# A change to a kernel

A Trainium2 kernel in raw Bass. Each change is traced through the code before it is run; then its result is given, and at the end why.

## The inputs

From the reference program:

~~~python
D_MODEL = 1024
BATCH = 1
SEQ = 256
DEPTH = 2
HEAD_DIM = 64
MEM_DIM = D_MODEL // 4
MEM_HEADS = MEM_DIM // HEAD_DIM
MEM_LEN = 256
FOX_DIM = D_MODEL - MEM_DIM
FOX_HEADS = FOX_DIM // HEAD_DIM
CONV_DIM = D_MODEL - MEM_DIM
CONV_WIDTH = 31
Q_BLOCK = 128
D_FF = ((8 * D_MODEL // 3 + 127) // 128) * 128
N_EXPERTS = 8
TOP_K = 2
EXPERT_FF = 7 * D_MODEL // 2
EXPERT_BLOCK = 128
N_FOX = (DEPTH + 1) // 2
N_CONV = DEPTH // 2
EPS = 1e-6
NEG_INF = -1e30
DEPTH_2 = 1
CHUNK = 64
N_DIFF_HEADS = 4
N_SB_HEADS = 8
DIFF_WIDTH = N_DIFF_HEADS * 2 * HEAD_DIM
SB_WIDTH = N_SB_HEADS * HEAD_DIM
MIX_WIDTH = DIFF_WIDTH + SB_WIDTH
IN_WIDTH = 3 * MIX_WIDTH
D_FF_2 = 4 * D_MODEL
ROPE_THETA = 10000.0
NORM_EPS = 1e-6
N_MOD = 6
_drawn_inputs = setup_inputs
def setup_inputs(seed=0):
    out = dict(first_inputs(seed))
    for name, value in second_inputs(seed + 1).items():
        if name != "x":
            out[name + "_2"] = value
    return out
def setup_inputs(seed=0):
    import zlib
    import numpy as np
    out = dict(_drawn_inputs(seed))
    spreads = {}
    factors = {'norm_mix': 3.631,
     'norm_mem': 8.0,
     'g_mq': 8.0,
     'g_mk': 8.0,
     'fox_g_q': 8.0,
     'fox_g_k': 7.895,
     'conv_b_in': 3.987,
     'conv_dw_b': 3.052,
     'conv_ln_g': 4.541,
     'conv_ln_b': 5.178,
     'ada_b_2': 3.416,
     'mix_norm_g_2': 8.0,
     'lambda_q1_2': 8.0,
     'lambda_k1_2': 8.0,
     'lambda_k2_2': 8.0,
     'diff_subln_g_2': 158.892,
     'ffn_norm_g_2': 18.603,
     'final_norm_g_2': 23.795}
    for name, (base, spread) in spreads.items():
        noise = np.random.default_rng([zlib.crc32(name.encode()), seed]).standard_normal(out[name].shape)
        drawn = base * np.exp(spread * noise) if base else spread * noise
        out[name] = __import__('jax').numpy.asarray(drawn.astype(out[name].dtype))
    for name, factor in factors.items():
        out[name] = (out[name] * factor).astype(out[name].dtype)
    return out
~~~

## The kernel

This version passes the check below. Parts that the changes do not touch are left out, as marked.

~~~python
from contextlib import ExitStack
import numpy as np
import concourse.bass as bass
from concourse import mybir
F32 = mybir.dt.float32
F32R = mybir.dt.float32r
I32 = mybir.dt.int32
U32 = mybir.dt.uint32
ALU = mybir.AluOpType
ACT = mybir.ActivationFunctionType
AX_X = mybir.AxisListType.X
P = 128
D = 1024
KT = D // P
T = 256
TT = T // P
HD = 64
FOX_HEADS = 12
MEM_HEADS = 4
FOX = FOX_HEADS * HD
MEM = MEM_HEADS * HD
CONV = 768
CT = CONV // P
TAPS = 31
# ... lines 25 to 44 left out
    return max(n for n, (chunk, _) in enumerate(order) if chunk == c) + 1
# ... lines 46 to 53 left out
MAXBLK = E + EXTRA
FF2 = 4096
EPS = 1e-6
NEG = -1e30
# ... lines 58 to 63 stand in the diff
C_EPS = 3 * P
C_ROT = C_EPS + 1
C_SUF = C_ROT + P
C_TRI = C_SUF + P
# ... lines 68 to 107 left out
V_MIX, V_MEM, V_FFN = 0, 16, 32
V_CB, V_DWB, V_LNG, V_LNB = 48, 60, 66, 72
# ... lines 110 to 112 left out
V_TAP = V_ADA + 48
V_BF = V_TAP + TAPS * CT
V_WF = V_BF + FOX_HEADS
V_RT = V_WF + KT * FOX_HEADS
V_END = V_RT + KT * E
# ... lines 118 to 140 left out
UNITS_A = (["mk0", "mv0", "mq0"] + [f"{w}{j}" for j in range(3) for w in ("fq", "fk", "fv")]
# ... lines 142 to 148 left out
SPLIT = [name for name in UNITS if not name.startswith("ada")]
POS = {name: p for p, name in enumerate(SPLIT)}
# ... lines 151 to 157 left out
U0 = len(UNITS_A)
POS0 = len([name for name in UNITS_A if name in POS])
MOE_ORDER = [(name[0], int(name[1:]), half) for name in ffn_order(MOE_CH, ("g", "u"), "d") for half in range(2)]
# ... lines 161 to 167 left out
        self.fills, self.drains, self.at = [0] * 8, [0] * 8, {}
    def add(self, name, bank, own_signal=False, own_drain=False):
        assert name not in self.at, name
        self.at[name] = (bank, self.fills[bank] + 1, self.drains[bank])
        if not own_drain:
            self.drains[bank] += 1
        if not own_signal:
            self.fills[bank] += 1
def build(nc, x_dram, mem_dram, c_dram, cst_dram, cols_dram, main_dram, moe_dram, out):
    ctx = ExitStack()
    with ctx:
        def sb(name, shape, dt=F32):
            return ctx.enter_context(nc.sbuf_tensor(name, shape, dt))
        sems = {}
        def sem(name):
            if name not in sems:
                sems[name] = ctx.enter_context(nc.semaphore(name))
            return sems[name]
        raw = sb("raw", [P, RAW, UW])
        wh = sb("wh", [P, SPL, UW], F32R)
        wl = sb("wl", [P, SPL, UW], F32R)
        xh = sb("xh", [P, KT, T], F32R)
        xl = sb("xl", [P, KT, T], F32R)
        ah = sb("ah", [P, 2, 512], F32R)
        al = sb("al", [P, 2, 512], F32R)
        hT = sb("hT", [P, KT, T])
        big = sb("big", [P, 8192])
        sqz = sb("sqz", [P, 2048])
        cst = sb("cst", [P, C_END])
        cols = sb("cols", [P, V_END])
        att_p = sb("att_p", [P, 3, 512])
        att_pT = sb("att_pT", [P, 2, 512])
        rn = sb("rn", [P, T])
        rn_mem = sb("rn_mem", [P, T])
        lsf = sb("lsf", [P, 2, TT, FOX_HEADS])
# ... lines 203 to 209 left out
        lam = sb("lam", [P, 8])
# ... lines 211 to 215 left out
        plan_f = sb("plan_f", [P, 16, 16])
        kidx = sb("kidx", [P, 2, TT], U32)
        yidx = sb("yidx", [P, 2, TT], U32)
        kept = sb("kept", [P, 2, TT])
        gkept = sb("gkept", [P, 2, TT])
# ... lines 221 to 226 stand in the diff
        ln_mark = sb("ln_mark", [P, 1])
        marks = sb("marks", [P, 4])
        lt8 = sb("lt8", [P, E, E + 1])
# ... lines 230 to 235 left out
        def cc(at, n=P):
            return cst[:, at:at + n]
        ident, headones, ones, rot = cc(C_ID), cc(C_HEAD), cc(C_ONES), cc(C_ROT)
        sufx, tri, eps = cc(C_SUF), cc(C_TRI), cc(C_EPS, 1)
        def flat(t):
            return t[:, :, :].rearrange("p a b -> p (a b)")
        def view(at, a, b, base=None):
# ... lines 243 to 245 left out
        vv = view(6144, TT, 1024)
        mem0 = view(0, KT, T)
        x_sq = big[:, 6144:8192]
# ... lines 249 to 252 left out
        mem1 = view(3328, KT, T)
# ... lines 254 to 270 left out
        normed = view(0, KT, T, sqz)
        negc = rn[0:FOX_HEADS, :]
        GATES = 5
        def gate(h):
            at = 3 * P * (h % GATES)
            return sqz[:, at:at + 3 * P]
        xgh = flat(xh)[:, 0:KT * CAP].rearrange("p (a b) -> p a b", a=KT)
# ... lines 278 to 284 stand in the diff
        rope_sin = sqz[:, 1536:2048].rearrange("p (a b) -> p a b", a=2)
        att_flat = flat(att_p)
        sb_m = att_flat[:, 0:768].rearrange("p (a b) -> p a b", a=2)
        sb_a = att_flat[:, 768:1536].rearrange("p (a b) -> p a b", a=2)
        def pair_of(t, j):
            return t[:, 2 * j:2 * j + 2, :].rearrange("p a b -> p (a b)")
# ... lines 291 to 294 left out
        y_rows = nc.dram_tensor("y_rows", (MAXBLK + 1, P, D), F32).ap()
        gate_rows = nc.dram_tensor("gate_rows", (FOX_HEADS, 3 * P), F32).ap()
        x_by_row = x_rows.rearrange("a p f -> (a p) f")
        y_by_row = y_rows.rearrange("a p f -> (a p) f")
        S = Sessions()
        def product(name, b):
            S.add(name, b, own_signal=True)
# ... lines 302 to 313 stand in the diff
            S.add(f"qsum{k}", 3)
            S.add(f"qrms{k}", 3)
        maps = []
        def add_maps(kinds):
            first = len(maps)
            maps.extend(kinds)
            return range(first, len(maps))
# ... lines 321 to 443 left out
        def bank(name):
            return ps[:, S.at[name][0], :]
        def claim(pe, name):
            b, _, k = S.at[name]
            if k:
                pe.wait_ge(sem(f"drained{b}"), k)
        def wait_filled(eng, name):
            b, k, _ = S.at[name]
            eng.wait_ge(sem(f"filled{b}"), k)
        def wait_drained(eng, name):
            b, _, k = S.at[name]
            eng.wait_ge(sem(f"drained{b}"), k + 1)
        def filled(name):
            return sem(f"filled{S.at[name][0]}")
        def drained(name):
            return sem(f"drained{S.at[name][0]}")
# ... lines 460 to 462 left out
        def squares_in(eng, k, j):
# ... lines 464 to 466 left out
            else:
                eng.wait_ge(sem("norm_sq"), 4 * k + j + 1)
        def past_moe(count, nb):
            return count if nb is None else nb * MOE_UNITS + count
        def wait_done(eng, name, nb=None):
            eng.wait_ge(sem("unit_done"), past_moe(POS[name] + 1, nb))
        def wait_loaded(eng, n, nb=None):
# ... lines 474 to 480 stand in the diff
        def wait_hi(eng, name, k=KT - 1):
            eng.wait_ge(sem("norm_hi"), KT * SPLIT_STREAM[name] + k + 1)
        POOL_TILES = {"mem0": 0, "x": 0, "ffn0": 0, "mem1": KT, "mix1": 0, "mix2": 0, "ffn2": 0}
        def wait_lo(eng, name, k=None):
            before = list(POOL_TILES)[:SPLIT_STREAM[name]]
            by_pool, mine = sum(POOL_TILES[b] for b in before), POOL_TILES[name]
            if mine and (k is None or k < mine):
                eng.wait_ge(sem("norm_lo_pool"), by_pool + (mine if k is None else k + 1))
            if mine < KT and (k is None or k >= mine):
                eng.wait_ge(sem("norm_lo_dve"), KT * len(before) - by_pool + (KT if k is None else k + 1) - mine)
        block = ctx.enter_context(nc.Block())
        @block.sync
        def _(sp):
            def load(n, nb=None):
                if n >= RAW:
                    before = UNITS[n - RAW]
                    if before not in POS:
                        sp.wait_ge(sem("ada_done"), int(before[3:]) + 1)
                    elif n >= U0 + RAW or n < U0:
                        sp.wait_ge(sem("lo_ready"), past_moe(POS[before] + 1, nb))
                    else:
                        sp.wait_ge(sem("lo_ready"), past_moe(POS0 + n - U0 - RAW + 1, nb))
                src = main_dram[n:n + 1, :, :].rearrange("a p f -> p (a f)")
                sp.dma_start(raw[:, n % RAW, :], src).then_inc(sem(f"ring_loaded{n % RAW}"), 16)
            def load_expert(j, e):
# ... lines 506 to 516 stand in the diff
                sp.dma_start(x_rows.rearrange("a p f -> p a f"),
# ... lines 518 to 524 stand in the diff
                if n == 2:
                    sp.dma_start(cst[:, C_ROT:C_END], cst_dram[:, C_ROT:C_END]).then_inc(sem("ld_cst_rest"), 16)
            for j in range(MOE_UNITS):
                sp.wait_ge(sem("lo_ready"), POS0 + j - RAW + 1)
                load_expert(j, slice(0, 1))
                if j == 20:
                    sp.wait_ge(sem("x_scattered"), 16 * 2 * TT)
                    sp.dma_start(x_blk, x_rows[1:2, :, :].rearrange("a p f -> p (a f)")).then_inc(sem("x_loaded"), 16)
            sp.wait_ge(sem("moe_plan"), 2)
# ... lines 534 to 538 left out
                    sp.wait_ge(sem("lo_ready"), i * MOE_UNITS + POS0 + MOE_UNITS + j - RAW + 1)
# ... lines 540 to 551 left out
            for k in range(0, KT, 2):
                wait_raw(sp, "final", k + 1)
                sp.dma_start(out[:, T * k:T * (k + 2)], sqz[:, T * k:T * (k + 2)]).then_inc(sem("stored"), 16)
            sp.wait_ge(sem("stored"), 16 * KT // 2)
        @block.gpsimd
        def _(pool):
            def zero_keys(keys, name):
                pool.memset(keys[:, :, :], 0.0).then_inc(sem(name), 1)
            def subtract_hi(name, src=normed):
                for k in range(POOL_TILES[name]):
                    wait_hi(pool, name, k)
                    pool.tensor_tensor(xl[:, k, :], src[:, k, :], xh[:, k, :].bitcast(F32),
                                       ALU.subtract).then_inc(sem("norm_lo_pool"), 1)
# ... lines 565 to 571 stand in the diff
            def mask_gate(h):
                pool.wait_ge(sem(f"gate_loaded{h % GATES}"), 16 * (h // GATES + 1))
                for at in (0, 2 * P):
                    pool.tensor_tensor(gate(h)[:, at:at + P], gate(h)[:, at:at + P], cc(C_FOXM),
# ... lines 576 to 677 left out
        def _(act):
# ... lines 679 to 682 left out
                act.wait_ge(sem("act_step"), step[0])
            def split_hi(p, nb=None):
                n = NUMBER[SPLIT[p]]
                wait_loaded(act, n, nb)
# ... lines 687 to 692 stand in the diff
                    return
                if nb is None and p >= POS0:
                    wait_loaded(act, U0 + p - POS0)
                    wait_done(act, name)
                    act.activation(wh[:, p % SPL, :], raw[:, (U0 + p - POS0) % RAW, :],
                                   ACT.Copy).then_inc(sem("hi_ready"), 1)
                else:
                    split_hi(p, nb)
            def square(src, dst, j):
                act.activation(dst[:, 512 * j:512 * j + 512], pair_of(src, j), ACT.Square).then_inc(sem("norm_sq"), 1)
            def norm_sd(k, scale):
                wait_filled(act, f"nsum{k}")
                act.activation(scale[:, :], bank(f"nsum{k}")[:, 0:T], ACT.Sqrt, scale=1.0 / D,
                               bias=eps).then_inc(drained(f"nsum{k}"), 1)
            def norm_sd_by_token(k):
                wait_filled(act, f"nsum{k}")
                act.activation(rcol[:, :], bank(f"nsum{k}")[:, 0:TT], ACT.Sqrt, scale=1.0 / D,
                               bias=eps).then_inc(drained(f"nsum{k}"), 1)
            def warm(func):
                n = warmed[0]
                warmed[0] += 1
                act.activation(warm_out[:, n:n + 1], ones[:, 0:1], func)
            warmed = [0]
            def norm_hi(name, src=normed):
# ... lines 717 to 722 stand in the diff
                    act.activation(xh[:, k, :], normed[:, k, :], ACT.Identity,
                                   bias=mod[:, at + k:at + k + 1]).then_inc(sem("norm_hi"), 1)
            def qk_square(k):
                name = QK_UNITS[k]
                wait_done(act, name)
                if k >= 2:
                    wait_filled(act, f"qsum{k - 2}")
                act.activation(qk_squares(k), bank(name).rearrange("p (a b) -> p a b", a=2),
                               ACT.Square).then_inc(sem("qk_sq"), 1)
            def qk_sd(k):
# ... lines 733 to 770 stand in the diff
            link(act.activation(lsf[:, 1, :, :], lsf[:, 1, :, :], ACT.Exp))
            act.activation(lsf[:, 1, :, :], lsf[:, 1, :, :], ACT.Ln, bias=1.0).then_inc(sem("fox_log1p"), 1)
            def fox_step(i):
                n = len(fox_maps)
                if 0 <= i - T_LAG < n:
# ... lines 776 to 780 left out
                    act.activation(att_pT[:, a % 2, 0:w], bank(f"pT{a}")[:, 0:w], ACT.Copy).then_inc(drained(f"pT{a}"), 1)
                if i < n:
# ... lines 783 to 785 left out
                    for t, (lo, hi) in enumerate(((0, w0), (w0, w1))):
                        act.activation(att_p[:, a % 3, lo:hi], att_p[:, a % 3, lo:hi], ACT.Exp,
                                       bias=nmx[:, a % 3, t:t + 1],
                                       accum_out=ssum[:, a % 3, t:t + 1]).then_inc(sem("att_exp"), 1)
                if i > PV_LAG and (i - PV_LAG) % 2 == 1:
                    g = (i - PV_LAG) // 2
                    act.wait_ge(sem("att_pv"), 2 * (g + 1))
                    act.activation(fox_out(g)[0], fox_pv(g), ACT.Copy).then_inc(sem("mix_hi"), 1)
            def slot(h):
                u = h // 2
                if h % 2 == 0:
                    if FOX_UNITS[u - 1] in QK_UNITS:
                        qk_sd(QK_UNITS.index(FOX_UNITS[u - 1]))
                else:
                    name = FOX_UNITS[u]
                    if name in QK_UNITS:
# ... lines 802 to 815 stand in the diff
                if h in FOX_STEP:
                    fox_step(FOX_STEP[h])
            for h in range(5, 2 * len(FOX_UNITS)):
# ... lines 819 to 821 left out
            def attention(rng, meanwhile=None, before=None):
                n, a0 = len(rng), rng[0]
                for i in range(n + PV_LAG + 1):
                    if before:
                        before(i)
                    if i < n:
# ... lines 828 to 830 left out
                        for t, (lo, hi) in enumerate(((0, w0), (w0, w1))):
                            act.activation(att_p[:, a % 3, lo:hi], att_p[:, a % 3, lo:hi], ACT.Exp,
                                           bias=nmx[:, a % 3, t:t + 1],
# ... lines 834 to 893 left out
            def diagonals(first, last):
                for n in range(first, last):
# ... lines 896 to 899 left out
                    act.activation(diag[:, n % DIAG_RING, :], ident, ACT.Copy,
                                   scale=cols[:, at:at + 1]).then_inc(sem("diag_ready"), 1)
            for n, name in enumerate(CI_ORDER):
# ... lines 903 to 908 left out
                for t in range(2):
                    c = 2 * j + t
                    if j < 3:
                        ins = act.activation(abuf[:, c, :], bank(name)[:, T * t:T * t + T], ACT.Identity,
                                             bias=cols[:, V_CB + c:V_CB + c + 1])
                    else:
                        ins = act.activation(glu_gate[:, t, :], bank(name)[:, T * t:T * t + T], ACT.Sigmoid,
                                             bias=cols[:, V_CB + c:V_CB + c + 1])
# ... lines 917 to 966 left out
                               scale=cols[:, V_FFN + 8 + k:V_FFN + 9 + k]).then_inc(sem("norm_raw"), 1)
# ... lines 968 to 987 left out
                    act.activation(wh[:, p % SPL, :], raw[:, n % RAW, :], ACT.Copy).then_inc(sem("hi_ready"), 1)
# ... lines 989 to 1083 left out
            def sub_sd(q):
                wait_filled(act, f"sub{q}")
                act.activation(sub_c[:, q, :], bank(f"sub{q}")[:, 0:TT], ACT.Sqrt, scale=1.0 / P,
                               bias=eps).then_inc(drained(f"sub{q}"), 1)
# ... lines 1088 to 1129 left out
            for j in range(4):
                wait_drained(act, f"down2_{j}")
                square(hT, sqz, j)
            norm_sd_by_token(7)
        @block.tensor
        def _(pe):
            mm = nc.tensor.matmul
            def exact(out_, left, right, start, stop, **kw):
                (lh, ll), (rh, rl) = left, right
# ... lines 1139 to 1146 stand in the diff
                claim(pe, name)
# ... lines 1148 to 1160 stand in the diff
                    ins = mm(bank(f"nsum{k}")[:, t:t + 1], src[:, at:at + P], ones[:, 0:1], start=(c == first and t == 0),
                             stop=(c == last), skip_group_check=True)
                return ins
            def norm_sum_by_token(k, idle):
                claim(pe, f"nsum{k}")
# ... lines 1166 to 1170 left out
                ins.then_inc(filled(f"nsum{k}"), 1)
# ... lines 1172 to 1180 left out
            def head_sum(k):
                pe.wait_ge(sem("qk_sq"), k + 1)
                claim(pe, f"qsum{k}")
                for a in range(2):
                    for t in range(TT):
                        at = 4 * a + 2 * t
                        ins = mm(bank(f"qsum{k}")[:, at:at + 2], qk_squares(k)[:, a, P * t:P * t + P],
                                 headones[:, 0:P:HD], start=True, stop=True, skip_group_check=True)
                ins.then_inc(filled(f"qsum{k}"), 1)
            def head_spread(k):
                pe.wait_ge(sem("qk_rms"), k + 1)
                claim(pe, f"qrms{k}")
                for a in range(2):
                    for t in range(TT):
                        at, to = 4 * a + 2 * t, T * a + P * t
# ... lines 1196 to 1206 stand in the diff
                    ins = exact(bank(name)[:, T * t:T * t + T], (h[:, k, c], l[:, k, c]), (xh[:, k, :], xl[:, k, :]),
                                k == 0 and (t == 0 or not ready), k == KT - 1, skip_group_check=bool(ready))
                    if half_done and not ready and (t, k) == (0, KT - 1):
                        half_done()
# ... lines 1211 to 1233 stand in the diff
                        claim(pe, f"{acc}{j}")
                h, l = weights(name, 2, nb)
                pe.wait_ge(sem("hid_lo"), count)
                a = [t[:, c % 2, :].rearrange("p (k n) -> p k n", k=2) for t in (ah, al)]
                for o in range(KT):
                    for k in range(2):
                        n = slice(P * o, P * o + P)
# ... lines 1241 to 1245 left out
                ins.then_inc(sem("unit_done"), 1)
            def keep_running(name, n):
                claim(pe, name)
                for _ in range(n):
# ... lines 1250 to 1276 stand in the diff
                    a = i
                    m, s = maps[a], bank(f"sc{a}")
                    if i == 0:
                        for name in ("mk0", "mq0"):
# ... lines 1281 to 1288 left out
                    ins.then_inc(filled(f"sc{a}"), 1)
# ... lines 1290 to 1548 left out
                    pe.wait_ge(sem("lo_ready"), i * MOE_UNITS + p + 1)
# ... lines 1550 to 1726 left out
        def _(dve):
# ... lines 1728 to 1733 left out
            def stt(out_, in0, scalar, in1, op0, op1):
                return V.scalar_tensor_tensor(out=out_, in0=in0, scalar=scalar, in1=in1, op0=op0, op1=op1)
            def col(at):
                return cols[:, at:at + 1]
            def rest(out_, whole, leading):
                return V.tensor_tensor(out_, whole, leading.bitcast(F32), ALU.subtract)
            def split_lo(p, nb=None):
                n = NUMBER[SPLIT[p]]
                dve.wait_ge(sem("hi_ready"), past_moe(p + 1, nb))
                rest(wl[:, p % SPL, :], raw[:, n % RAW, :], wh[:, p % SPL, :]).then_inc(sem("lo_ready"), 1)
            def split_after(name, nb=None):
                p = POS[name] + SPL
                if p >= len(SPLIT):
                    return
                if nb is None and p >= POS0:
                    dve.wait_ge(sem("hi_ready"), p + 1)
                    rest(wl[:, p % SPL, :], raw[:, (U0 + p - POS0) % RAW, :],
# ... lines 1751 to 1756 stand in the diff
                wait_drained(dve, f"nsum{k}")
                link(V.reciprocal(scale[:, :], scale[:, :]))
            def root_by_token(k):
                wait_drained(dve, f"nsum{k}")
                V.reciprocal(rcol[:, :], rcol[:, :]).then_inc(sem("rms"), 1)
# ... lines 1762 to 1765 left out
            def norm_raw(src, gain, scale, dst=normed):
                for k in range(KT):
                    stt(dst[:, k, :], src[:, k, :], gain[:, k:k + 1], scale, ALU.mult,
                        ALU.mult).then_inc(sem("norm_raw"), 1)
            def norm_lo(name, src=normed):
                for k in range(POOL_TILES[name], KT):
                    wait_hi(dve, name, k)
                    rest(xl[:, k, :], src[:, k, :], xh[:, k, :]).then_inc(sem("norm_lo_dve"), 1)
            def norm_split(name, src, gain, scale, dst=normed):
                for k in range(KT + 2):
                    if k < KT:
                        stt(dst[:, k, :], src[:, k, :], gain[:, k:k + 1], scale, ALU.mult,
                            ALU.mult).then_inc(sem("norm_raw"), 1)
                    if k >= 2:
                        wait_hi(dve, name, k - 2)
                        rest(xl[:, k - 2, :], dst[:, k - 2, :], xh[:, k - 2, :]).then_inc(sem("norm_lo_dve"), 1)
            def norm_shifted(name, gain, scale, at):
                for k in range(KT + 2):
                    if k < KT:
                        stt(normed[:, k, :], hT[:, k, :], gain[:, k:k + 1], scale, ALU.mult,
                            ALU.mult).then_inc(sem("norm_raw"), 1)
                    if k >= 2:
                        t = k - 2
                        wait_hi(dve, name, t)
                        stt(xl[:, t, :], normed[:, t, :], mod[:, at + t:at + t + 1], xh[:, t, :].bitcast(F32), ALU.add,
                            ALU.subtract).then_inc(sem("norm_lo_dve"), 1)
            def head_root(k):
                wait_drained(dve, f"qsum{k}")
                link(V.reciprocal(rq[:, k % 2, :], rq[:, k % 2, :]))
                V.tensor_copy(rq_by_head[:, :, :],
                              rq[:, k % 2, :].unsqueeze(2).broadcast_to([P, 8, HD])).then_inc(sem("qk_rms"), 1)
            def qk_scale(name, outs):
# ... lines 1798 to 1800 left out
                r2 = flat(rq_by_head).rearrange("p (a b) -> p a b", a=2)
                for dst, lo, hi, gain in outs:
                    ins = stt(dst, heads[lo:hi, :, :], gain[lo:hi, :], r2[lo:hi, :, :], ALU.mult, ALU.mult)
                ins.then_inc(drained(name), 1)
# ... lines 1805 to 1832 stand in the diff
            dve.wait_ge(sem("fox_log1p"), 1)
            stt(lsf[:, 0, :, :], lsf[:, 0, :, :], 0.0, lsf[:, 1, :, :], ALU.min,
                ALU.subtract).then_inc(sem("fox_logf"), 1)
            dve.wait_ge(sem("keys_zeroed"), 1)
            keys("mk0", kz, FOX_HEADS, col(V_GMK))
# ... lines 1838 to 1950 left out
                dve.wait_ge(sem("norm_sq"), 4 * k + j + 1)
# ... lines 1952 to 1980 left out
            for name in ffn_order(FF0_CH, ("g", "u"), "d"):
# ... lines 1982 to 1987 left out
                n = NUMBER[SPLIT[POS[name] + SPL]] + 1
                while UNITS[n] not in POS:
                    modulation(int(UNITS[n][3:]))
                    n += 1
# ... lines 1992 to 1997 stand in the diff
                residual(f"down0_{j}", j)
            for j in (1, 2, 3):
                add_squares(3, j)
            norm_rms(3, rn)
            norm_split("mix1", hT, gains(V_MIX + 8), rn[:, :])
# ... lines 2003 to 2005 left out
            stt(gs[:, 1, :], mod[:, 32:40], 1.0, gains(V_FFN2), ALU.add, ALU.mult).then_inc(sem("gs_ready"), 1)
# ... lines 2007 to 2085 left out
                dve.wait_ge(sem("norm_sq"), 4 * 4 + j + 1)
# ... lines 2087 to 2167 left out
                    dve.wait_ge(sem("hi_ready"), i * MOE_UNITS + p + 1)
                    rest(wl[:, p % SPL, :], raw[:, n % RAW, :], wh[:, p % SPL, :]).then_inc(sem("lo_ready"), 1)
# ... lines 2170 to 2386 left out
    for j, (kind, c, half) in enumerate(MOE_ORDER):
# ... lines 2388 to 2400 left out
    for at, name in ((V_MIX, "norm_mix"), (V_MEM, "norm_mem"), (V_FFN, "norm_ffn"), (V_CB, "conv_b_in"),
                     (V_DWB, "conv_dw_b"), (V_LNG, "conv_ln_g"), (V_LNB, "conv_ln_b"), (V_MIX2, "mix_norm_g_2"),
                     (V_FFN2, "ffn_norm_g_2"), (V_FIN2, "final_norm_g_2"), (V_SUB, "diff_subln_g_2"),
                     (V_ADA, "ada_b_2"), (V_TAP, "conv_dw")):
        put(at, A[name])
    for at, name in ((V_FGQ, "fox_g_q"), (V_FGK, "fox_g_k"), (V_GMQ, "g_mq"), (V_GMK, "g_mk")):
# ... lines 2407 to 2432 left out
~~~

## The check

Each version is built for the chip and then run in the instruction-level simulator with its race detector on. The run must end, and the outputs must be finite and agree with the reference within bounds. A version can fail by a data race, a semaphore race, a deadlock, NaN or inf, wrong values, a read of memory that it has not written, or a refusal by the build. The simulator fills memory that was never written with NaN and refuses most reads of bytes that still belong to an earlier tile.

## Change 1, to the kernel above

~~~diff
--- before.py
+++ after.py
@@ -58,6 +58,7 @@
 SCALE = HD ** -0.5
 LAMBDA_INIT = 0.2
 UW = 2048
+HALF = UW // 2
 RAW = 6
 SPL = 3
 C_ID, C_HEAD, C_ONES = 0, P, 2 * P
@@ -221,6 +222,9 @@
         kfl = sb("kfl", [P, 2, TT])
         klast = sb("klast", [P, 2, TT])
         rcol = sb("rcol", [P, TT])
+        tok_ms = sb("tok_ms", [P, 2, TT])
+        tok_eps = sb("tok_eps", [P, 2, TT])
+        tok_r = sb("tok_r", [P, 2, TT])
         rq = sb("rq", [P, 2, 8])
         rq_by_head = sb("rq_by_head", [P, 8, HD])
         sub_c = sb("sub_c", [P, 4, TT])
@@ -278,7 +282,7 @@
         xgl = flat(xl)[:, 0:KT * CAP].rearrange("p (a b) -> p a b", a=KT)
         sg = att_p
         idle_tile = att_pT[:, 0, 0:P]
-        forget = att_p[0:FOX_HEADS, 2, 0:T]
+        gate_w = plan_f[:, 0:6, :].rearrange("p a b -> p (a b)").rearrange("p (k n) -> p k n", k=KT)
         router_w = cols[:, V_RT:V_END].rearrange("p (k n) -> p k n", k=KT)
         sb_b = view(0, 4, 3 * P, sqz)
         sub_q = view(0, 4, T, sqz)
@@ -302,12 +306,11 @@
         S.add("idle_start", 5, own_signal=True, own_drain=True)
         S.add("nsum0", 6)
         product("mk0", 7)
-        S.add("idle_mem0", 3, own_signal=True, own_drain=True)
         S.add("nsum1", 4)
-        S.add("lam", 5)
-        S.add("foxf", 6)
-        S.add("flT", 6)
+        S.add("flT", 5)
+        S.add("lam", 6)
         S.add("cum", 6)
+        S.add("memr", 4)
         for u in range(1, len(FOX_UNITS)):
             product(FOX_UNITS[u], u % 3)
         for k in range(8):
@@ -474,7 +477,7 @@
             turns = 16 * (n // RAW + 1)
             eng.wait_ge(sem(f"ring_loaded{n % RAW}"), turns if nb is None else nb * (16 * MOE_UNITS // RAW) + turns)
         RAW_STREAM = {name: r for r, name in enumerate(
-            ("mem0", "x", "ffn0", "mem1", "mix1", "ffn1", "mix2", "ffn2", "final"))}
+            ("ffn0", "mem1", "mix1", "ffn1", "mix2", "ffn2", "final"))}
         SPLIT_STREAM = {name: s for s, name in enumerate(("mem0", "x", "ffn0", "mem1", "mix1", "mix2", "ffn2"))}
         def wait_raw(eng, name, k=KT - 1):
             eng.wait_ge(sem("norm_raw"), KT * RAW_STREAM[name] + k + 1)
@@ -506,11 +509,15 @@
                 s = (U0 + j) % RAW
                 src = moe_dram[e, j:j + 1, :, :].rearrange("a b p f -> p (a b f)")
                 sp.dma_start(raw[:, s, :], src).then_inc(sem(f"ring_loaded{s}"), 16)
-            load(0)
-            sp.dma_start(flat(mem0), mem_dram).then_inc(sem("ld_mem"), 16)
+            first = main_dram[0:1, :, :].rearrange("a p f -> p (a f)")
+            sp.dma_start(raw[:, 0, 0:HALF], first[:, 0:HALF]).then_inc(sem("first_half_loaded"), 16)
+            sp.dma_start(cols[:, :], cols_dram).then_inc(sem("ld_cols"), 16)
+            sp.dma_start(flat(mem0)[:, 0:HALF], mem_dram[:, 0:HALF]).then_inc(sem("ld_mem"), 16)
+            sp.dma_start(raw[:, 0, HALF:UW], first[:, HALF:UW]).then_inc(sem("ring_loaded0"), 16)
+            sp.dma_start(flat(mem0)[:, HALF:UW], mem_dram[:, HALF:UW]).then_inc(sem("ld_mem_rest"), 16)
+            load(1)
+            sp.dma_start(flat(hT), x_dram).then_inc(sem("ld_x"), 16)
             sp.dma_start(cst[:, 0:C_ROT], cst_dram[:, 0:C_ROT]).then_inc(sem("ld_cst"), 16)
-            sp.dma_start(cols[:, :], cols_dram).then_inc(sem("ld_cols"), 16)
-            sp.dma_start(flat(hT), x_dram).then_inc(sem("ld_x"), 16)
             def zero_rows():
                 sp.wait_ge(sem("keys_zeroed"), 1)
                 zeros = kz[:, 8:12, :].rearrange("p a b -> p (a b)").unsqueeze(1)
@@ -518,7 +525,7 @@
                              zeros.broadcast_to([P, MAXBLK + 1, D])).then_inc(sem("rows_zeroed"), 16)
                 sp.dma_start(y_rows[E - 1:MAXBLK + 1, :, :].rearrange("a p f -> p a f"),
                              zeros.broadcast_to([P, MAXBLK + 2 - E, D])).then_inc(sem("rows_zeroed"), 16)
-            for n in range(1, U0):
+            for n in range(2, U0):
                 if n == NUMBER["fk1"]:
                     zero_rows()
                 load(n)
@@ -565,7 +572,10 @@
             pool.memset(idle_tile, 0.0).then_inc(sem("idle_tile"), 1)
             pool.wait_ge(sem("idle_tile"), 1)
             zero_keys(kz, "keys_zeroed")
-            subtract_hi("x")
+            for j in range(4):
+                pool.wait_ge(sem("ld_mem" if j < 2 else "ld_mem_rest"), 16)
+                pool.tensor_tensor(sqz[:, 512 * j:512 * j + 512], pair_of(mem0, j), pair_of(mem0, j),
+                                   ALU.mult).then_inc(sem("mem_sq"), 1)
             def load_gate(h):
                 pool.dma_start(gate(h), gate_rows[h:h + 1, :].broadcast_to([P, 3 * P])).then_inc(
                     sem(f"gate_loaded{h % GATES}"), 16)
@@ -687,6 +697,14 @@
                 if p >= SPL:
                     wait_done(act, SPLIT[p - SPL], nb)
                 act.activation(wh[:, p % SPL, :], raw[:, n % RAW, :], ACT.Copy).then_inc(sem("hi_ready"), 1)
+            def split_hi_half(p, half):
+                if (p, half) == (0, 0):
+                    act.wait_ge(sem("first_half_loaded"), 16)
+                else:
+                    wait_loaded(act, p)
+                at = slice(HALF * half, HALF * half + HALF)
+                act.activation(wh[:, p, at], raw[:, p, at], ACT.Copy).then_inc(
+                    sem("hi_ready" if half else "hi_half_ready"), 1)
             def split_after(name, nb=None):
                 p = POS[name] + SPL
                 if p >= len(SPLIT):
@@ -717,6 +735,9 @@
                 for k in range(KT):
                     wait_raw(act, name, k)
                     act.activation(xh[:, k, :], src[:, k, :], ACT.Copy).then_inc(sem("norm_hi"), 1)
+            def weighted_hi(src, at, k):
+                act.activation(xh[:, k, :], src[:, k, :], ACT.Copy,
+                               scale=cols[:, at + k:at + k + 1]).then_inc(sem("norm_hi"), 1)
             def norm_hi_shifted(name, at):
                 for k in range(KT):
                     wait_raw(act, name, k)
@@ -733,38 +754,60 @@
                 wait_filled(act, f"qsum{k}")
                 if k >= 2:
                     wait_filled(act, f"qrms{k - 2}")
-                act.activation(rq[:, k % 2, :], bank(f"qsum{k}")[:, 0:8], ACT.Sqrt, scale=1.0 / HD,
-                               bias=eps).then_inc(drained(f"qsum{k}"), 1)
+                if k >= 8:
+                    act.activation(rq[:, k % 2, :], bank(f"qsum{k}")[:, 0:8], ACT.Sqrt, scale=1.0 / HD,
+                                   bias=eps).then_inc(drained(f"qsum{k}"), 1)
+                    return
+                of = int(k > 0)
+                act.wait_ge(sem("tok_eps_ready"), of + 1)
+                roots, sums = (v.rearrange("p (a t n) -> p a t n", a=2, t=TT)
+                               for v in (rq[:, k % 2, :], bank(f"qsum{k}")[:, 0:8]))
+                for t in range(TT):
+                    ins = act.activation(roots[:, :, t, :], sums[:, :, t, :], ACT.Sqrt, scale=1.0 / HD,
+                                         bias=tok_eps[:, of, t:t + 1])
+                ins.then_inc(drained(f"qsum{k}"), 1)
             def qk_spread(k):
                 wait_filled(act, f"qrms{k}")
                 act.activation(flat(rq_by_head), bank(f"qrms{k}"), ACT.Copy).then_inc(drained(f"qrms{k}"), 1)
             def values_out(name, dst, nb=None):
                 wait_done(act, name, nb)
                 act.activation(dst, bank(name).rearrange("p (a b) -> p a b", a=TT), ACT.Copy).then_inc(drained(name), 1)
-            split_hi(0)
+            def values_scaled_out(name, dst, of):
+                wait_done(act, name)
+                act.wait_ge(sem("tok_r_ready"), 1)
+                for t in range(TT):
+                    ins = act.activation(dst[:, t, :], bank(name)[:, T * t:T * t + T], ACT.Copy,
+                                         scale=tok_r[:, of, t:t + 1])
+                ins.then_inc(drained(name), 1)
+            split_hi_half(0, 0)
+            act.wait_ge(sem("ld_cols"), 16)
             act.wait_ge(sem("ld_mem"), 16)
+            for k in range(2):
+                weighted_hi(mem0, V_MEM, k)
+            split_hi_half(0, 1)
+            for k in range(2, KT):
+                if k == 4:
+                    act.wait_ge(sem("ld_mem_rest"), 16)
+                weighted_hi(mem0, V_MEM, k)
+            split_hi_half(1, 0)
+            split_hi_half(1, 1)
+            act.wait_ge(sem("ld_x"), 16)
             for j in range(4):
-                square(mem0, sqz, j)
+                act.activation(x_sq[:, 512 * j:512 * j + 512], pair_of(hT, j), ACT.Square).then_inc(sem("norm_sq"), 2)
+            split_hi(2)
             act.wait_ge(sem("ld_cst"), 16)
             warm(ACT.Sqrt)
-            norm_sd(0, rn_mem)
-            norm_hi("mem0", mem0)
-            act.wait_ge(sem("ld_x"), 16)
-            for j in range(4):
-                square(hT, x_sq, j)
-            split_hi(1)
-            norm_sd(1, rn)
-            split_hi(2)
             qk_square(0)
             split_after("mk0")
             wait_done(act, "mv0")
-            norm_hi("x")
-            wait_filled(act, "foxf")
-            act.activation(forget, bank("foxf")[0:FOX_HEADS, 0:T], ACT.Copy).then_inc(drained("foxf"), 1)
+            for k in range(KT):
+                weighted_hi(hT, V_MIX, k)
+            qk_sd(0)
+            act.wait_ge(sem("tok_eps_ready"), 2)
+            act.activation(flat(tok_r), flat(tok_ms), ACT.Sqrt).then_inc(sem("tok_sd"), 1)
             split_after("mv0")
             wait_filled(act, "nsum1")
-            values_out("mv0", vv[:, :, FOX:D])
-            qk_sd(0)
+            values_scaled_out("mv0", vv[:, :, FOX:D], 0)
             wait_filled(act, "lam")
             act.activation(lam[:, 2:4], bank("lam")[:, 0:2], ACT.Exp).then_inc(drained("lam"), 1)
             act.wait_ge(sem("fox_negabs"), 1)
@@ -802,14 +845,15 @@
                         qk_square(QK_UNITS.index(name))
                     else:
                         at = T * int(name[2])
-                        values_out(name, vv[:, :, at:at + T])
+                        values_scaled_out(name, vv[:, :, at:at + T], 1)
                     if h == 5:
                         qk_spread(0)
+                        wait_filled(act, "memr")
+                        act.activation(rn_mem[:, :], bank("memr")[:, 0:T], ACT.Copy).then_inc(drained("memr"), 1)
                     elif FOX_UNITS[u - 1] in QK_UNITS:
                         qk_spread(QK_UNITS.index(FOX_UNITS[u - 1]))
                     split_after(name)
                 if h == 7:
-                    wait_lo(act, "x")
                     wait_filled(act, "cum")
                     act.activation(negc, bank("cum")[0:FOX_HEADS, 0:T], ACT.Copy,
                                    scale=-1.0).then_inc(sem("negc_ready"), 1)
@@ -1139,8 +1183,11 @@
                 mm(out_, lh, rh, start=start, stop=False, **kw)
                 mm(out_, lh, rl, start=False, stop=False, **kw)
                 return mm(out_, ll, rh, start=False, stop=stop, **kw)
-            def weights(name, k, nb=None):
-                pe.wait_ge(sem("lo_ready"), past_moe(POS[name] + 1, nb))
+            def weights(name, k, nb=None, halves=False):
+                if halves:
+                    pe.wait_ge(sem("lo_half_ready"), POS[name] + 1)
+                else:
+                    pe.wait_ge(sem("lo_ready"), past_moe(POS[name] + 1, nb))
                 s = POS[name] % SPL
                 return [w[:, s, :].rearrange("p (k n) -> p k n", k=k) for w in (wh, wl)]
             def turn(name, pieces):
@@ -1148,13 +1195,6 @@
                 for at, src in pieces:
                     ins = pe.transpose(bank(name)[:, at:at + P], src, ident)
                 ins.then_inc(filled(name), 1)
-            def norm_sum(k, src=sqz):
-                claim(pe, f"nsum{k}")
-                for j in range(KT):
-                    if j % 2 == 0:
-                        pe.wait_ge(sem("norm_sq"), 4 * k + j // 2 + 1)
-                    ins = mm(bank(f"nsum{k}")[:, 0:T], ones, src[:, T * j:T * j + T], start=(j == 0), stop=(j == KT - 1))
-                ins.then_inc(filled(f"nsum{k}"), 1)
             def add_by_token(k, c, src, first=0, last=KT - 1):
                 for t in range(TT):
                     at = T * c + P * t
@@ -1196,11 +1236,13 @@
                         ins = pe.transpose(bank(f"qrms{k}")[:, to:to + P],
                                            rq_by_head[:, at:at + 2, :].rearrange("p a b -> p (a b)"), ident)
                 ins.then_inc(filled(f"qrms{k}"), 1)
-            def by_channels(name, nb=None, ready=None, half_done=None):
-                h, l = weights(name, KT, nb)
+            def by_channels(name, nb=None, ready=None, half_done=None, halves=False):
+                h, l = weights(name, KT, nb, halves)
                 claim(pe, name)
                 steps = [(t, k) for k in range(KT) for t in range(2)] if ready else [(t, k) for t in range(2) for k in range(KT)]
                 for t, k in steps:
+                    if halves and (t, k) == (0, KT // 2):
+                        pe.wait_ge(sem("lo_ready"), POS[name] + 1)
                     if ready and t == 0:
                         ready(k)
                     c = slice(P * t, P * t + P)
@@ -1211,23 +1253,19 @@
                 ins.then_inc(sem("unit_done"), 1)
             def arriving(stream):
                 return lambda k: wait_lo(pe, stream, k)
-            def by_tokens(name, nb=None, half_done=None):
-                h, l = weights(name, KT, nb)
+            def by_tokens(name, nb=None, half_done=None, halves=False):
+                h, l = weights(name, KT, nb, halves)
                 claim(pe, name)
                 for t in range(TT):
                     for k in range(KT):
+                        if halves and (t, k) == (0, KT // 2):
+                            pe.wait_ge(sem("lo_ready"), POS[name] + 1)
                         c = slice(P * t, P * t + P)
                         ins = exact(bank(name)[:, T * t:T * t + T], (xh[:, k, c], xl[:, k, c]), (h[:, k, :], l[:, k, :]),
                                     k == 0, k == KT - 1)
                     if half_done and t == 0:
                         half_done()
                 ins.then_inc(sem("unit_done"), 1)
-            def by_heads(name, w, n, stream):
-                claim(pe, name)
-                for k in range(KT):
-                    wait_raw(pe, stream, k)
-                    ins = mm(bank(name)[0:n, 0:T], w[:, k, :], normed[:, k, :], start=(k == 0), stop=(k == KT - 1))
-                ins.then_inc(filled(name), 1)
             def down(name, acc, c, last, count, nb=None, pair_done=None):
                 if c == 0:
                     for j in range(4):
@@ -1250,27 +1288,42 @@
                     pe.transpose(bank(name)[:, 0:P], ident, ident)
             claim(pe, "idle_start")
             pe.wait_ge(sem("idle_tile"), 1)
-            for _ in range(20):
+            for _ in range(18):
                 mm(bank("idle_start")[:, 0:P], idle_tile, idle_tile, start=True, stop=True)
+            by_channels("mk0", ready=arriving("mem0"), halves=True)
+            by_tokens("mv0", halves=True)
             pe.wait_ge(sem("ld_cst"), 16)
-            norm_sum(0)
-            keep_running("idle_mem0", 16)
-            by_channels("mk0", ready=arriving("mem0"))
-            norm_sum(1, x_sq)
+            claim(pe, "nsum1")
+            pe.wait_ge(sem("x_sq_added"), 3)
+            for c in range(2):
+                ins = add_by_token(1, c, x_sq, 0, 1)
+            ins.then_inc(filled("nsum1"), 1)
+            claim(pe, "nsum0")
+            pe.wait_ge(sem("mem_sq"), 4)
+            pe.wait_ge(sem("mem_sq_added"), 2)
+            for c in (0, 1, 6, 7):
+                ins = add_by_token(0, c, sqz, 0, 7)
+            ins.then_inc(filled("nsum0"), 1)
+            claim(pe, "flT")
+            pe.wait_ge(sem("gate_w_ready"), 1)
+            pe.wait_ge(sem("ld_x"), 16)
+            for k in range(KT):
+                for t in range(TT):
+                    at = FOX_HEADS * t
+                    ins = mm(bank("flT")[:, at:at + FOX_HEADS], hT[:, k, P * t:P * t + P], gate_w[:, k, :],
+                             start=(k == 0 and t == 0), stop=(k == KT - 1), skip_group_check=True)
+            ins.then_inc(filled("flT"), 1)
+            head_sum(0)
             pe.wait_ge(sem("lam_prod"), 2)
             claim(pe, "lam")
             mm(bank("lam")[:, 0:2], ones, lam[:, 0:2], start=True, stop=True).then_inc(filled("lam"), 1)
-            by_tokens("mv0")
-            head_sum(0)
-            pe.wait_ge(sem("ld_cols"), 16)
-            by_heads("foxf", cols[:, V_WF:V_RT].rearrange("p (k n) -> p k n", k=KT), FOX_HEADS, "x")
-            claim(pe, "flT")
-            for t in range(TT):
-                ins = mm(bank("flT")[:, FOX_HEADS * t:FOX_HEADS * t + FOX_HEADS], forget[:, P * t:P * t + P],
-                         ident[0:FOX_HEADS, 0:FOX_HEADS], start=True, stop=True)
-            ins.then_inc(filled("flT"), 1)
             by_channels("mq0", ready=arriving("x"))
             head_spread(0)
+            claim(pe, "memr")
+            pe.wait_ge(sem("tok_r_ready"), 1)
+            for t in range(TT):
+                ins = pe.transpose(bank("memr")[:, P * t:P * t + P], tok_r[:, 0, t:t + 1].broadcast_to([P, P]), ident)
+            ins.then_inc(filled("memr"), 1)
             def fox_step(i):
                 n = len(fox_maps)
                 if i < n:
@@ -1751,6 +1804,21 @@
                          wh[:, p % SPL, :]).then_inc(sem("lo_ready"), 1)
                 else:
                     split_lo(p, nb)
+            def split_lo_half(p, half):
+                dve.wait_ge(sem("hi_ready" if half else "hi_half_ready"), p + 1)
+                at = slice(HALF * half, HALF * half + HALF)
+                rest(wl[:, p, at], raw[:, p, at], wh[:, p, at]).then_inc(
+                    sem("lo_ready" if half else "lo_half_ready"), 1)
+            def weighted_lo(name, src, at, k):
+                wait_hi(dve, name, k)
+                stt(xl[:, k, :], src[:, k, :], col(at + k), xh[:, k, :].bitcast(F32), ALU.mult,
+                    ALU.subtract).then_inc(sem("norm_lo_dve"), 1)
+            def token_means(k, of):
+                wait_filled(dve, f"nsum{k}")
+                V.tensor_scalar(tok_ms[:, of, :], bank(f"nsum{k}")[:, 0:TT], 1.0 / D, EPS, ALU.mult,
+                                ALU.add).then_inc(drained(f"nsum{k}"), 1)
+                wait_drained(dve, f"nsum{k}")
+                V.tensor_scalar(tok_eps[:, of, :], tok_ms[:, of, :], EPS, None, ALU.mult).then_inc(sem("tok_eps_ready"), 1)
             def gains(at):
                 return cols[:, at:at + KT]
             def norm_rms(k, scale):
@@ -1805,28 +1873,54 @@
             def keys(name, keys_, at, gain):
                 qk_scale(name, [(keys_[0:HD, at:at + 4:2, :], 0, HD, gain),
                                 (keys_[HD:P, at + 1:at + 4:2, :], HD, P, gain)])
-            split_lo(0)
+            split_lo_half(0, 0)
             dve.wait_ge(sem("ld_cols"), 16)
+            for k in range(2):
+                weighted_lo("mem0", mem0, V_MEM, k)
+            split_lo_half(0, 1)
+            for k in range(2, KT):
+                weighted_lo("mem0", mem0, V_MEM, k)
+            split_lo_half(1, 0)
+            split_lo_half(1, 1)
+            V.tensor_tensor(gate_w, cols[:, V_WF:V_RT].rearrange("p (k n) -> p k n", k=KT),
+                            cols[:, V_MIX:V_MIX + KT].unsqueeze(2).broadcast_to([P, KT, FOX_HEADS]),
+                            ALU.mult).then_inc(sem("gate_w_ready"), 1)
+            for j in (1, 2, 3):
+                dve.wait_ge(sem("norm_sq"), 2 * (j + 1))
+                if j > 1:
+                    dve.wait_ge(sem("x_sq_added"), j - 1)
+                V.tensor_tensor(x_sq[:, 0:512], x_sq[:, 0:512], x_sq[:, 512 * j:512 * j + 512],
+                                ALU.add).then_inc(sem("x_sq_added"), 1)
+            for j in (1, 2):
+                dve.wait_ge(sem("mem_sq"), j + 1)
+                if j > 1:
+                    dve.wait_ge(sem("mem_sq_added"), j - 1)
+                V.tensor_tensor(sqz[:, 0:512], sqz[:, 0:512], sqz[:, 512 * j:512 * j + 512],
+                                ALU.add).then_inc(sem("mem_sq_added"), 1)
+            split_lo(2)
             dve.wait_ge(sem("ld_cst"), 16)
             V.tensor_scalar(gq8[:, 0:1], col(V_FGQ), SCALE, None, ALU.mult)
             V.tensor_scalar(gq8[:, 1:3], cols[:, V_GMQ:V_GMQ + 2], SCALE, None, ALU.mult)
             link(V.tensor_tensor(lam[:, 4:5], col(V_LQ), col(V_LK), ALU.mult))
             V.tensor_tensor(lam[:, 0:1], lam[:, 4:5], headones[:, 0:1], ALU.mult).then_inc(sem("lam_prod"), 1)
             V.tensor_tensor(lam[:, 1:2], lam[:, 4:5], headones[:, HD:HD + 1], ALU.mult).then_inc(sem("lam_prod"), 1)
-            norm_rms(0, rn_mem)
-            norm_split("mem0", mem0, gains(V_MEM), rn_mem[:, :], mem0)
-            split_lo(1)
-            norm_rms(1, rn)
-            norm_raw(hT, gains(V_MIX), rn[:, :])
-            split_lo(2)
-            norm_lo("x")
+            for k in range(2):
+                weighted_lo("x", hT, V_MIX, k)
+            token_means(0, 0)
+            token_means(1, 1)
+            for k in range(2, KT):
+                weighted_lo("x", hT, V_MIX, k)
             split_after("mk0")
+            dve.wait_ge(sem("tok_sd"), 1)
+            V.reciprocal(flat(tok_r), flat(tok_r)).then_inc(sem("tok_r_ready"), 1)
+            head_root(0)
             split_after("mv0")
-            head_root(0)
             wait_filled(dve, "flT")
-            V.tensor_tensor(lsf[:, 0, :, :], bank("flT")[:, 0:2 * FOX_HEADS].rearrange("p (a b) -> p a b", a=2),
-                            cols[:, V_BF:V_BF + FOX_HEADS].unsqueeze(1).broadcast_to([P, TT, FOX_HEADS]),
-                            ALU.add).then_inc(drained("flT"), 1)
+            dve.wait_ge(sem("tok_r_ready"), 1)
+            for t in range(TT):
+                ins = stt(lsf[:, 0, t, :], bank("flT")[:, FOX_HEADS * t:FOX_HEADS * t + FOX_HEADS], tok_r[:, 1, t:t + 1],
+                          cols[:, V_BF:V_BF + FOX_HEADS], ALU.mult, ALU.add)
+            ins.then_inc(drained("flT"), 1)
             wait_drained(dve, "flT")
             stt(lsf[:, 1, :, :], lsf[:, 0, :, :], -1.0, lsf[:, 0, :, :], ALU.mult,
                 ALU.min).then_inc(sem("fox_negabs"), 1)
@@ -1992,6 +2086,7 @@
                 if name == "g1":
                     dve.wait_ge(sem("ld_mem1"), 16)
                     wait_lo(dve, "ffn0")
+                    wait_drained(dve, "memr")
                     norm_raw(mem1, gains(V_MEM + 8), rn_mem[:, :])
             for j in range(4):
                 wait_done(dve, f"d{FF0_CH - 1}")
~~~

### Trace

1. Hunks in order.
- `HALF` = 1024.
- Three [P,2,2] token buffers are added.
- `gate_w` aliases `plan_f[:, 0:6, :]`, and `forget` goes.
- Sessions: `idle_mem0` and `foxf` go, `flT` moves to bank 5, and `memr` joins bank 4.
- `RAW_STREAM` loses mem0 and x.
- Sync loads are split and reordered.
- Pool computes `mem_sq` into sqz.
- ACT gets half splits, weighted hi tiles, per-token roots and scaled values.
- The `wait_lo(act, "x")` at h = 7 goes.
- PE gets half waits, token sums, a direct `flT` and the `memr` transpose.
- DVE gets half lows, weighted lows, `token_means`, `gate_w`, and a wait before mem1.

2. Is the first weight unit ordered by halves? `first_half_loaded` covers raw slot 0 columns 0:1024, and `ring_loaded0` at 16 covers the rest. ACT increments `hi_half_ready` to 1 and `hi_ready` to 1, then both to 2 for unit 1. DVE mirrors this into `lo_half_ready` and `lo_ready`. With KT = 8 and n = 256, the first half holds k = 0..3. `by_channels("mk0")` iterates k outermost, so `(0, 4)` is the first use of k = 4. `by_tokens("mv0")` reaches `(0, 4)` after t = 0, k = 3. The `lo_ready` wait therefore comes before any second-half read. Unit 2 uses full splits and `hi_ready` 3. `range(2, U0)` still contains n == 2 for `ld_cst_rest`.

3. Does each reader of mem0 have its data? `ld_mem` covers flat columns 0:1024, k = 0..3. ACT waits `ld_mem_rest` at k == 4. DVE's `weighted_lo` waits norm_hi k+1, which follows ACT's waits. Pool waits `ld_mem` for j = 0, 1 and `ld_mem_rest` for j = 2, 3. Both ACT and DVE wait `ld_cols` before using the gains.

4. Do the stream counts still agree? mem0 and x each give 8 norm_hi and 8 norm_lo_dve, and `POOL_TILES` is 0 for both. norm_raw loses 16 increments, and the table loses two names at 8 each, so ffn0 now waits from 1. The norm_sq total was 4 + 4; now four squares add 2 each, again 8, so stream 2 still counts from 9. DVE waits 4, 6 and 8, meaning two, three and four squares done. An increment of 2 on a compute instruction is unusual. The Trainium skill overview gives 1 for compute semaphores. No printed builder check rejects 2, and the arithmetic uses it consistently, so this remains a residual risk.

5. Can x tiles overwrite xh/xl under the mem0 products? ACT waits `wait_done(act, "mv0")` before the x `weighted_hi`. mv0 is the last mem0 consumer, and DVE's x lows wait norm_hi 9 onward. This is ordered.

6. Are the square sums complete? For x, j = 1, 2, 3 are added into columns 0:512 with `x_sq_added` 1, 2, 3. PE waits 3 and reads c = 0, 1, with start at c = 0, t = 0 and stop at c = 1. For mem, j = 1 and 2 are folded in. PE waits mem_sq 4 and mem_sq_added 2, then reads c = 0, 1, 6, 7, so j = 3 enters as chunks 6 and 7. Column t = 1 is first written without start. By the PSUM page, the start at t = 0 clears the bank's bits, so that write overwrites. Chained adds on sqz and x_sq wait on their own counters.

7. Bank sessions. Bank 6: nsum0, lam, cum, in PE order; lam's claim needs drain 1 from `token_means(0, 0)`. Bank 4: nsum1, memr; memr's claim needs drain 1 from `token_means(1, 1)`, and ACT drains memr. Bank 5: idle_start has its own signal and drain, and the same PE then writes flT with a start at (0, 0). The DVE read waits `filled`. Bank 3 loses only an uncounted session. Each filled/drained count has one ordered incrementer at a time.

8. Is there a cycle?
- PE: mk0, mv0, nsum1, nsum0, flT, head_sum(0), lam, mq0, head_spread(0), memr.
- ACT after mk0: qk_square(0), split 3, mv0 done, eight x hi tiles, then qk_sd(0), needing qsum0 and tok_eps 1.
- DVE: x lows 0 and 1, nsum0 and nsum1 means, lows 2..7, split_lo(3) on hi_ready 4 already issued, then tok_sd.
- qsum0 needs qk_sq, nsum squares, gate_w and ld_x, none behind qk_sd.
- ACT then issues tok_sd, DVE gives tok_r_ready and head_root(0), and ACT's split 4 gives hi_ready 5.
- Scaled mv0 waits for tok_r_ready, which comes before DVE's split_after("mv0").
- At h = 5 memr needs tok_r_ready and head_spread(0), both available.
No cycle appears.

9. Is the mathematics equivalent? With s² = ms + EPS, the unnormalized head gives sqrt(mean raw² + EPS·s²), and `tok_eps` is EPS·`tok_ms` with EPS already in `tok_ms`. Columns 4a + 2t + n match `(a t n)`. k = 0 is mk0 and uses the memory tokens; the others below k = 8 use x. Values receive 1/s by token partition. `gate_w` is V_WF times V_MIX, 8 × 12 = 96 = 6 × 16 columns, and flT is multiplied by `tok_r[:, 1, t]`.

10. `memr` transposes a [P,P] broadcast of r[token], so every output row holds r along tokens: rn_mem as before. The zero step is in the free dimension only. DVE reads rn_mem after `wait_drained(dve, "memr")`, count 2. Each new stt has at most one PSUM tensor.

11. Lifetimes. `vv` starts at 6144 over x_sq; ACT keeps `wait_filled(act, "nsum1")` before writing mv0, so PE's reads are over, and the DVE adds preceded them. Gates reuse sqz after cum, behind nsum0 in PE order. rn is no longer the x scale, so dropping `wait_lo(act, "x")` before negc leaves no reader exposed. hT is changed only much later by residuals.

12. What is now earlier? `qk_square(0)` formerly followed `norm_sd(1, rn)`; now it may run before nsum1 is read and while Pool still reads mem0. The location of `qk_squares` is left out. The old code held normed x in sqz at that time, which argues against sqz. An overlap with mem0 cannot be excluded. Other early users of `plan_f`, and leftover calls of the removed `norm_sum` or `by_heads`, if any, are also in omitted lines.

13. No fault follows from the printed lines. The riskiest visible new access is the mv0 output over x_sq, closed by `wait_filled(act, "nsum1")`. The unseen placement of `qk_squares` is the main doubt, which would be a race. The forecast is a pass.

Verdict before the run: it passes the check (chance of passing: 70 in 100).

### Result

The version passed the check.

## Why change 1 passed

A near version failed with a semaphore race:

~~~text
SemaphoreRace: Activation (I-1278) waits for semaphore $102 ld_mem >= 16, which can be met by SP (I-54) (incremented it to 16) and also by SP (I-56) (incremented it to 32): on hardware the wait may pass after either.
~~~

From that version to this one:

~~~diff
--- before.py
+++ after.py
@@ -515,5 +515,5 @@
             sp.dma_start(flat(mem0)[:, 0:HALF], mem_dram[:, 0:HALF]).then_inc(sem("ld_mem"), 16)
             sp.dma_start(raw[:, 0, HALF:UW], first[:, HALF:UW]).then_inc(sem("ring_loaded0"), 16)
-            sp.dma_start(flat(mem0)[:, HALF:UW], mem_dram[:, HALF:UW]).then_inc(sem("ld_mem"), 16)
+            sp.dma_start(flat(mem0)[:, HALF:UW], mem_dram[:, HALF:UW]).then_inc(sem("ld_mem_rest"), 16)
             load(1)
             sp.dma_start(flat(hT), x_dram).then_inc(sem("ld_x"), 16)
@@ -574,5 +574,5 @@
             zero_keys(kz, "keys_zeroed")
             for j in range(4):
-                pool.wait_ge(sem("ld_mem"), 16 * (j // 2 + 1))
+                pool.wait_ge(sem("ld_mem" if j < 2 else "ld_mem_rest"), 16)
                 pool.tensor_tensor(sqz[:, 512 * j:512 * j + 512], pair_of(mem0, j), pair_of(mem0, j),
                                    ALU.mult).then_inc(sem("mem_sq"), 1)
@@ -788,5 +788,5 @@
             for k in range(2, KT):
                 if k == 4:
-                    act.wait_ge(sem("ld_mem"), 32)
+                    act.wait_ge(sem("ld_mem_rest"), 16)
                 weighted_hi(mem0, V_MEM, k)
             split_hi_half(1, 0)
~~~

The easiest place to break was the mem0 load, now two DMAs that nothing orders. SP issues `flat(mem0)[:, 0:HALF]` on `ld_mem` and `flat(mem0)[:, HALF:UW]` on `ld_mem_rest`. Each semaphore therefore has one increment of 16, and each wait for 16 means that all of that half has landed. ACT takes tiles 0 to 3 after `ld_mem` and waits for `sem("ld_mem_rest")` at `k == 4`. Pool does the same with `"ld_mem" if j < 2 else "ld_mem_rest"`.

In the near version both halves incremented `ld_mem`. The message says that ACT's wait for 16 can be met by SP I-54 (to 16) and by I-56 (to 32). These are likely the two halves' DMAs, which are the only printed increments of that semaphore. The rule comes from the message and from the Trainium skill's DMA page: a DMA's 16 is made of completions from up to 16 independent engines. With two DMAs in flight on one semaphore, early completions of the second can fill the count before the first has landed. ACT could then read mem0 tiles still being written (not run). The waits for 32 needed both loads in full; the weak ones were the waits for 16, ACT's, which the message names, and Pool's for j = 0 and 1.

The trace in hindsight. The forecast was right. Step 3 decided it for the data: it placed k = 0..3 under `ld_mem` and the rest under `ld_mem_rest`. It never asked why two semaphores are needed, or whether a wait for 16 could be met by either DMA, so the real risk was closed only in passing. Step 11 on the gates' reuse of sqz and on hT rested on left-out lines, as did step 12 on `qk_squares`, `plan_f` and leftover calls. The pass settles those doubts for the simulator, and settles that the increment of 2 in step 4 was accepted by build and checker. It does not settle them for a chip.

To carry over. When one load is split into several DMAs in flight at once, check that a wait meant for one piece uses a semaphore that no other piece increments. A wait for 16 on a shared semaphore does not say which piece has landed.
